# A change to a kernel

A Trainium2 kernel in Tile. Each change is traced through the code before it is run; then its result is given, and at the end why.

## The inputs

From the reference program:

~~~python
D_MODEL = 1024
BATCH = 1
SEQ = 1024
DEPTH = 1
ATT_HEADS = 4
ATT_QK_DIM = 64
ATT_V_DIM = 2 * ATT_QK_DIM
ATT_WIDTH = ATT_HEADS * ATT_V_DIM
Q_BLOCK = 128
NEG_LOGIT = -1e30
REL_BUCKETS = 32
REL_MAX_DIST = 128
LRU_WIDTH = 512
LRU_BLOCKS = 8
LRU_BLOCK_W = LRU_WIDTH // LRU_BLOCKS
LRU_CONV = 4
LRU_C = 8.0
SC_WIDTH = 512
SC_CONV = 3
CF_WIDTH = 512
CF_CONV = 31
N_BRANCH = 4
BRANCH_WIDTH = 512
FFN_HIDDEN = -(-8 * D_MODEL // (3 * 256)) * 256
PLE_DIM = 256
EPS = 1e-6
IN_WIDTHS = (ATT_WIDTH, ATT_WIDTH, ATT_WIDTH,
             LRU_WIDTH, LRU_WIDTH,
             SC_WIDTH, SC_WIDTH, SC_WIDTH,
             CF_WIDTH, CF_WIDTH,
             N_BRANCH * D_MODEL)
IN_TOTAL = sum(IN_WIDTHS)
kernel_name = "hybrid_parallel_gated_mixers"
_first_inputs = setup_inputs
_narrow_inputs = setup_inputs
~~~

The reference program's inputs, by name, type and shape:

~~~text
x: float32 [1, 1024, 1024]
p: float32 [1, 1, 1024, 256]
rel_bias: float32 [32, 4]
g_pre_mix: float32 [1, 1024]
w_in: float32 [1, 1024, 9216]
att_lambda: float32 [1, 4, 64]
att_subnorm_g: float32 [1, 128]
lru_conv_w: float32 [1, 4, 512]
lru_conv_b: float32 [1, 512]
lru_wa: float32 [1, 8, 64, 64]
lru_ba: float32 [1, 8, 64]
lru_wx: float32 [1, 8, 64, 64]
lru_bx: float32 [1, 8, 64]
lru_lambda: float32 [1, 512]
sc_conv_w: float32 [1, 3, 512]
cf_conv_w: float32 [1, 31, 512]
cf_conv_b: float32 [1, 512]
cf_ln_g: float32 [1, 512]
cf_ln_b: float32 [1, 512]
gate_b: float32 [1, 4, 1024]
w_branch: float32 [1, 4, 512, 1024]
w_o: float32 [1, 1024, 1024]
g_post_mix: float32 [1, 1024]
g_pre_ffn: float32 [1, 1024]
w_ffn_in: float32 [1, 1024, 5632]
w_ffn_out: float32 [1, 2816, 1024]
g_post_ffn: float32 [1, 1024]
w_ple_in: float32 [1, 256, 1024]
g_ple: float32 [1, 1024]
w_ple_gate: float32 [1, 1024, 1024]
~~~

## The kernel

This version passes the check below.

~~~python
import math
from contextlib import ExitStack
import numpy as np
import concourse.bass as bass
import concourse.tile as tile
from concourse import mybir
from concourse.masks import make_identity
from concourse._compat import with_exitstack
F32 = mybir.dt.float32
F32R = mybir.dt.float32r
AF = mybir.ActivationFunctionType
ALU = mybir.AluOpType
AX = mybir.AxisListType.X
P = 128
S = 1024
D = 1024
NK = D // P
NT = S // P
HF = 512
HEADS = 4
BW = 512
NB = BW // P
HID = 2816
CF_K = 31
LAG = 2
NF = HID // P
EPS = 1e-6
LAM_INIT = 0.8 - 0.6 * math.exp(0.0)
C_Q, C_K, C_V, C_LX, C_LG, C_SB, C_SC, C_SX, C_CA, C_CG, C_GATE = [512 * i for i in range(11)]
MASKED = -8e30
U_BUFS, T_BUFS, T2_BUFS, RAW_BUFS, W_BUFS = 38, 6, 8, 2, 2
@with_exitstack
def tile_hybrid_layer(ctx: ExitStack, tc: tile.TileContext, a):
    nc = tc.nc
    x = a["x"][0]
    w_in = a["w_in"][0]
    w_br = a["w_branch"][0]
    cpool = ctx.enter_context(tc.tile_pool(name="cpool", bufs=1))
    up = ctx.enter_context(tc.tile_pool(name="up", bufs=U_BUFS))
    tp = ctx.enter_context(tc.tile_pool(name="tp", bufs=T_BUFS))
    t2 = ctx.enter_context(tc.tile_pool(name="t2", bufs=T2_BUFS))
    wp = ctx.enter_context(tc.tile_pool(name="wp", bufs=W_BUFS))
    gp = ctx.enter_context(tc.tile_pool(name="gp", bufs=2))
    sp = ctx.enter_context(tc.tile_pool(name="sp", bufs=4))
    dram = ctx.enter_context(tc.tile_pool(name="dram", bufs=1, space=bass.MemoryType.DRAM))
    serial = [0]
    def nm(s):
        serial[0] += 1
        return f"{s}_{serial[0]}"
    def utile(shape, dt, s):
        return up.tile(shape, dt, tag="u", name=nm(s))
    def ttile(n, s):
        return tp.tile([P, n], F32, tag="t", name=nm(s))
    def t2tile(s, dt=F32, shape=None):
        return t2.tile(shape or [P, HF], dt, tag="t2", name=nm(s))
    def stile(n, s):
        return sp.tile([P, n], F32, tag=f"s{n}", name=nm(s))
    def split(dst_hi, dst_lo, src, eng=None):
        nc.scalar.activation(dst_hi, src, AF.Copy)
        (eng or nc.vector).tensor_sub(dst_lo, src, dst_hi.bitcast(F32))
    ident = cpool.tile([P, P], F32, name="ident")
    make_identity(nc, ident)
    misc = cpool.tile([P, 16], F32, name="misc")
    eps_t, warm, sub_g, neglam, sp8, nsp8 = [misc[:, i:j] for i, j in ((0, 1), (1, 2), (2, 3), (3, 4), (4, 8), (8, 12))]
    nc.vector.memset(eps_t, EPS)
    nc.scalar.activation(warm, eps_t, AF.Sqrt)
    def bcast(ap, n, s, eng=None):
        g = utile([P, n], F32, s)
        (eng or nc.scalar).dma_start(g, ap.broadcast_to([P, n]))
        return g
    def rms_scale(ss, n):
        r = stile(1, "rms")
        nc.scalar.activation(r, ss, AF.Sqrt, scale=1.0 / n, bias=eps_t)
        o = stile(1, "rstd")
        nc.vector.reciprocal(o, r)
        return o
    def sumsq(src, junk):
        ss = stile(1, "ss")
        nc.scalar.activation(junk, src, AF.Square, accum_out=ss)
        return ss
    class HalfT:
        def __init__(self, s):
            self.hi = [[utile([P, 2, HF], F32R, s + "h") for _ in range(4)] for _ in range(2)]
            self.lo = [[utile([P, 2, HF], F32R, s + "l") for _ in range(4)] for _ in range(2)]
        def part(self, tab, k, c0, n):
            h = c0 // HF
            return tab[h][k // 2][:, k % 2, c0 - h * HF:c0 - h * HF + n]
        def his(self, k, c0, n):
            return self.part(self.hi, k, c0, n)
        def los(self, k, c0, n):
            return self.part(self.lo, k, c0, n)
    def transpose_in(pool, tag, src, dst, t):
        h, c0 = t // 4, (t % 4) * P
        for b in range(2):
            ps = pool.tile([P, HF], F32, tag=tag, name=nm("tr"))
            for j in range(4):
                k = 4 * b + j
                nc.tensor.transpose(ps[:, j * P:(j + 1) * P], src[:, k * P:(k + 1) * P], ident)
            v = ps.rearrange("p (g j c) -> p g j c", g=2, j=2)
            for g in range(2):
                hi = dst.hi[h][2 * b + g][:, :, c0:c0 + P]
                lo = dst.lo[h][2 * b + g][:, :, c0:c0 + P]
                split(hi, lo, v[:, g])
    def load_w(src, nk=NK, eng=None):
        raw = wp.tile([P, NK, P], F32, tag="raw", name=nm("raw"), bufs=RAW_BUFS)
        nc.sync.dma_start(raw[:, :nk, :], src.rearrange("(k p) c -> p k c", p=P))
        hi = wp.tile([P, NK, P], F32R, tag="whi", name=nm("whi"))
        lo = wp.tile([P, NK, P], F32R, tag="wlo", name=nm("wlo"))
        split(hi[:, :nk, :], lo[:, :nk, :], raw[:, :nk, :], eng)
        return hi, lo
    def load_row_w(src, shape, eng=None):
        raw = wp.tile(shape, F32, tag="raw", name=nm("raw"), bufs=RAW_BUFS)
        nc.sync.dma_start(raw, src)
        hi = wp.tile(shape, F32R, tag="whi", name=nm("whi"))
        lo = wp.tile(shape, F32R, tag="wlo", name=nm("wlo"))
        split(hi, lo, raw, eng)
        return hi, lo
    def load_row(src, shape, eng=None):
        raw = wp.tile(shape, F32, tag="raw", name=nm("raw"), bufs=RAW_BUFS)
        nc.sync.dma_start(raw, src)
        hi = utile(shape, F32R, "rwh")
        lo = utile(shape, F32R, "rwl")
        split(hi, lo, raw, eng)
        return hi, lo
    def mm3(ps, triples, start=True, stop=True):
        n = len(triples)
        for i, (lh, ll, rh, rl) in enumerate(triples):
            nc.tensor.matmul(ps, lhsT=lh, rhs=rh, start=start and i == 0, stop=False)
            nc.tensor.matmul(ps, lhsT=lh, rhs=rl, start=False, stop=False)
            nc.tensor.matmul(ps, lhsT=ll, rhs=rh, start=False, stop=stop and i == n - 1)
    def run(steps):
        for f in steps:
            f()
    mm_pools = [ctx.enter_context(tc.tile_pool(name="pmmA", bufs=2, space=bass.MemoryType.PSUM))]
    mm_next = [0]
    def mmtile(s):
        mm_next[0] += 1
        return mm_pools[mm_next[0] // 2 % len(mm_pools)].tile([P, HF], F32, tag="mm", name=nm(s))
    psA = ExitStack()
    pta = psA.enter_context(tc.tile_pool(name="ptaA", bufs=2, space=bass.MemoryType.PSUM))
    psc = psA.enter_context(tc.tile_pool(name="pscA", bufs=2, space=bass.MemoryType.PSUM))
    ed = dram.tile([S, D], F32, name="ed")
    def embed():
        w, pT = [], {}
        def turn(h):
            if not w:
                w.extend(load_row_w(a["w_ple_in"][0][k * P:(k + 1) * P, :], [P, D], nc.gpsimd) for k in range(2))
            hi, lo = utile([P, 2, HF], F32R, "pTh"), utile([P, 2, HF], F32R, "pTl")
            for t in range(2):
                pt = t2tile("pt").rearrange("p (u c) -> p u c", u=2)
                r0 = h * HF + t * 256
                nc.sync.dma_start(pt, a["p"][0, 0, r0:r0 + 256, :].rearrange("(u p) c -> p u c", p=P))
                ps = mmtile("trp")
                for k in range(2):
                    for u in range(2):
                        nc.tensor.transpose(ps[:, (2 * k + u) * P:(2 * k + u + 1) * P], pt[:, u, k * P:(k + 1) * P], ident)
                split(hi[:, :, t * 256:(t + 1) * 256], lo[:, :, t * 256:(t + 1) * 256],
                      ps.rearrange("p (k c) -> p k c", k=2))
            pT[h] = hi, lo
        def group(t, c):
            hi, lo = pT[t // 4]
            ts, cs = slice((t % 4) * P, (t % 4 + 1) * P), slice(c * HF, (c + 1) * HF)
            pe = mmtile("pe")
            mm3(pe, [(hi[:, k, ts], lo[:, k, ts], w[k][0][:, cs], w[k][1][:, cs]) for k in range(2)])
            e = t2tile("e")
            nc.scalar.activation(e, pe, AF.Copy)
            nc.scalar.dma_start(ed[t * P:(t + 1) * P, cs], e)
        steps = []
        for h in range(2):
            steps.append(lambda h=h: turn(h))
            steps += [lambda t=t, c=c: group(t, c) for t in range(4 * h, 4 * h + 4) for c in range(2)]
        return steps
    v_hl = {}
    def load_v(b, load, eng=None):
        c = C_V + b * 256
        return [load(w_in[q * 512:(q + 1) * 512, c:c + 256].rearrange("(k p) c -> p k c", p=P), [P, 4, 256], eng)
                for q in range(2)]
    def proj_v(b, t, wv):
        if t % 2 == 0:
            v_hl[b, t // 2] = utile([P, 2, 2, 2, P], F32R, "vhl")
        ps = mmtile("pv")
        mm3(ps[:, 0:256], [(hT.his(k, t * P, P), hT.los(k, t * P, P), wv[k // 4][0][:, k % 4, :],
                            wv[k // 4][1][:, k % 4, :]) for k in range(NK)])
        v = v_hl[b, t // 2][:, t % 2]
        split(v[:, :, 0, :], v[:, :, 1, :], ps[:, 0:256].rearrange("p (h c) -> p h c", c=P))
    def proj(col, evac, eng=None):
        w = []
        ps = {}
        def step(h, part):
            if not w:
                w.extend(load_w(w_in[:, col:col + P], eng=eng))
            hi, lo = w
            if part == 0:
                ps[h] = mmtile("pz")
            ks = range(part * 4, part * 4 + 4)
            mm3(ps[h], [(hi[:, k, :], lo[:, k, :], hT.his(k, h * HF, HF), hT.los(k, h * HF, HF)) for k in ks],
                part == 0, part == 1)
            if part == 1:
                evac(h, ps[h])
        return [lambda h=h, part=part: step(h, part) for h in range(2) for part in range(2)]
    def proj_qk(h, eng=None):
        qs, kh, kl = [None] * 2, [None] * 2, [None]
        own = (slice(0, 64), slice(64, P))
        def evac_q(half, ps):
            s = slice(half * HF, (half + 1) * HF)
            for m in range(2):
                if half == 0:
                    qs[m] = utile([P, S], F32R, "qs")
                r, o = own[m], own[1 - m]
                nc.scalar.activation(qs[m][r, s], ps[r], AF.Copy)
                nc.vector.tensor_sub(qs[m][o, s], ps[r], qs[m][r, s].bitcast(F32))
        def evac_k(half, ps):
            s = slice(half * HF, (half + 1) * HF)
            for m in range(2):
                if half == 0:
                    kh[m] = utile([P, S], F32R, "kh")
                    if m == 1:
                        kl[0] = utile([P, S], F32R, "kl")
            for m in range(2):
                r, o = own[m], own[1 - m]
                nc.scalar.activation(kh[m][r, s], ps[r], AF.Copy)
                nc.scalar.activation(kh[m][o, s], ps[r], AF.Copy)
                nc.vector.tensor_sub(kl[0][r, s], ps[r], kh[m][r, s].bitcast(F32))
        return (qs, kh, kl), proj(C_Q + h * P, evac_q, eng) + proj(C_K + h * P, evac_k, eng)
    def head(h, qk):
        q_st, k_hi, k_lo = qk
        state = {}
        s1a = cpool.tile([P, NT], F32, name=f"s1a_{h}")
        ssa = cpool.tile([P, NT], F32, name=f"ssa_{h}")
        def scores(i):
            W = (i + 1) * P
            near = min(W, 256)
            qs = slice(i * P, (i + 1) * P)
            def score(ps, m, c0, c1):
                r = slice(m * 64, (m + 1) * 64)
                nc.tensor.matmul(ps, lhsT=q_st[m][:, qs], rhs=k_hi[m][:, c0:c1], start=True, stop=False)
                nc.tensor.matmul(ps, lhsT=q_st[m][r, qs], rhs=k_lo[0][r, c0:c1], start=False, stop=True)
            b8 = bias8[:, h, 256 - near:256]
            ss = stile(1, "sums")
            pm = []
            def soft(row, mx, m):
                p = ttile(S, "prob")
                nc.scalar.activation(p[:, :W], row, AF.Exp, bias=mx, scale=0.125,
                                     accum_out=s1a[:, i:i + 1] if m == 0 else ss)
                pm.append(p)
            if W <= HF:
                sc = psc.tile([P, 2, HF], F32, tag="sc", name=nm("sc"))
                for m in range(2):
                    score(sc[:, m, :W], m, 0, W)
                nv = sc[:, :, W - near:W]
                nc.vector.tensor_add(nv, nv, b8[:, None, :].broadcast_to([P, 2, near]))
                mx = stile(2, "mx")
                nc.vector.tensor_reduce(mx, sc[:, :, :W], axis=AX, op=ALU.max)
                nc.vector.tensor_scalar(mx, mx, -0.125, None, op0=ALU.mult)
                for m in range(2):
                    soft(sc[:, m, :W], mx[:, m:m + 1], m)
            else:
                for m in range(2):
                    sc = psc.tile([P, 2, HF], F32, tag="sc", name=nm("sc"))
                    score(sc[:, 0, S - W:HF], m, 0, W - HF)
                    score(sc[:, 1, :], m, W - HF, W)
                    row = sc.rearrange("p b c -> p (b c)")[:, S - W:S]
                    nc.vector.tensor_add(row[:, W - near:W], row[:, W - near:W], b8)
                    mx = stile(1, "mx")
                    nc.vector.tensor_reduce(mx, row, axis=AX, op=ALU.max)
                    nc.vector.tensor_scalar(mx, mx, -0.125, None, op0=ALU.mult)
                    soft(row, mx, m)
            rs = stile(1, "rs")
            nc.vector.reciprocal(rs, ss)
            ratio = stile(1, "ratio")
            nc.vector.tensor_scalar(ratio, rs, s1a[:, i:i + 1], neglam, op0=ALU.mult, op1=ALU.mult)
            nc.vector.scalar_tensor_tensor(pm[0][:, :W], in0=pm[1][:, :W], scalar=ratio, in1=pm[0][:, :W],
                                           op0=ALU.mult, op1=ALU.add)
            return pm[0]
        def turn(i, p):
            out = []
            for g0 in range(0, i + 1, 4):
                n = min(4, i + 1 - g0)
                ps = pta.tile([P, HF], F32, tag="ta", name=nm("ptr"))
                for j in range(n):
                    nc.tensor.transpose(ps[:, j * P:(j + 1) * P], p[:, (g0 + j) * P:(g0 + j + 1) * P], ident)
                th = t2tile("pth", F32R)
                tl = t2tile("ptl", F32R)
                split(th[:, :n * P], tl[:, :n * P], ps[:, :n * P])
                out += [(th[:, j * P:(j + 1) * P], tl[:, j * P:(j + 1) * P]) for j in range(n)]
            return out
        def weigh(i, pt):
            av = pta.tile([P, HF], F32, tag="ta", name=nm("av"))
            for kb, (ph, pl) in enumerate(pt):
                v = v_hl[h // 2, kb // 2][:, kb % 2, h % 2]
                nc.tensor.matmul(av[:, 0:256], lhsT=ph, rhs=v, start=kb == 0, stop=False)
                nc.tensor.matmul(av[:, 0:256], lhsT=pl, rhs=v, start=False, stop=kb == i)
            if i == 0:
                state["o"] = utile([P, NT, P], F32, "oall")
            o = state["o"][:, i, :]
            nc.scalar.activation(o, av[:, 0:P], AF.Copy)
            nc.vector.tensor_add(o, o, av[:, P:256])
            junk = t2tile("junk")
            nc.scalar.activation(junk[:, 0:P], o, AF.Square, accum_out=ssa[:, i:i + 1])
        def finish():
            oall = state["o"]
            r1 = stile(8, "r1")
            nc.vector.reciprocal(r1, s1a)
            f = stile(8, "f")
            nc.vector.tensor_mul(f, ssa, r1)
            nc.vector.tensor_mul(f, f, r1)
            nc.scalar.activation(f, f, AF.Sqrt, scale=1.0 / P, bias=eps_t)
            f2 = stile(8, "f2")
            nc.vector.reciprocal(f2, f)
            nc.vector.tensor_mul(f2, f2, r1)
            nc.vector.tensor_mul(oall, oall, f2[:, :, None].broadcast_to([P, NT, P]))
            y = utile([P, S], F32, "ya")
            for b in range(2):
                ps = pta.tile([P, HF], F32, tag="ta", name=nm("otr"))
                for j in range(4):
                    nc.tensor.transpose(ps[:, j * P:(j + 1) * P], oall[:, 4 * b + j, :], ident)
                nc.scalar.activation(y[:, b * HF:(b + 1) * HF], ps, AF.Copy, scale=sub_g)
            return y
        return scores, turn, weigh, finish
    def attention(qk, fills):
        heads, y, ended = {}, [], 0
        def scores(n):
            h, i = divmod(n, NT)
            if i == 0:
                heads[h] = head(h, qk[h])
            return heads[h][0](i)
        prob = {0: scores(0)}
        for n in range(HEADS * NT):
            h, i = divmod(n, NT)
            done, todo = fills[h]
            if n + 1 < HEADS * NT:
                prob[n + 1] = scores(n + 1)
            pt = heads[h][1](i, prob.pop(n))
            if i < done:
                run(todo[len(todo) * i // done:len(todo) * (i + 1) // done])
            heads[h][2](i, pt)
            if i == 1 and h > 0:
                y.append(heads[h - 1][3]())
        y.append(heads[HEADS - 1][3]())
        return y
    merged = [None] * NK
    mT = []
    def gates(b, y, first=False, last=False, between=None):
        if last:
            mT.append(HalfT("mT"))
        for d in range(NK):
            gh, gl = load_w(w_in[:, C_GATE + b * D + d * P:C_GATE + b * D + (d + 1) * P])
            bh, bl = load_w(w_br[b][:, d * P:(d + 1) * P], NB)
            if first:
                merged[d] = utile([P, S], F32, "mrg")
            gs = []
            for h in range(2):
                pg = mmtile("pg")
                mm3(pg, [(gh[:, k, :], gl[:, k, :], hT.his(k, h * HF, HF), hT.los(k, h * HF, HF)) for k in range(NK)])
                g = gp.tile([P, HF], F32, tag="g", name=nm("gate"))
                nc.scalar.activation(g, pg, AF.Sigmoid, bias=gvec[:, b * NK + d:b * NK + d + 1])
                gs.append(g)
            for h in range(2):
                s = slice(h * HF, (h + 1) * HF)
                g = gs[h]
                pb = mmtile("pb")
                mm3(pb, [(bh[:, k, :], bl[:, k, :], y[k][0][:, s], y[k][1][:, s]) for k in range(NB)])
                if first:
                    nc.vector.tensor_mul(merged[d][:, s], pb, g)
                else:
                    nc.vector.tensor_mul(g, pb, g)
                    nc.vector.tensor_add(merged[d][:, s], merged[d][:, s], g)
                if last:
                    split(mT[0].his(d, h * HF, HF), mT[0].los(d, h * HF, HF), merged[d][:, s])
                if between is not None:
                    between(2 * d + h)
    def conv(c, src, name, bias, j, K, t0, n, ops=None):
        def tap(k):
            sh = K - 1 - k
            a0 = max(t0, sh)
            if a0 >= t0 + n:
                return
            o = c[:, a0 - t0:n]
            nc.vector.scalar_tensor_tensor(o, in0=src[:, a0 - sh:t0 + n - sh], scalar=cv(name, j, k), in1=o,
                                           op0=ALU.mult, op1=ALU.add)
        def first():
            if bias is None:
                nc.vector.tensor_scalar(c, src[:, t0:t0 + n], cv(name, j, K - 1), None, op0=ALU.mult)
            else:
                nc.vector.tensor_scalar(c, src[:, t0:t0 + n], cv(name, j, K - 1), cv(bias, j),
                                        op0=ALU.mult, op1=ALU.add)
        return [first] + [lambda k=k: tap(k) for k in range(K - 1)]
    cf_u = []
    def cf_proj():
        def tile_steps(j):
            sg = []
            def evac_g(h, ps):
                if h == 0:
                    cf_u.append(utile([P, S], F32, "cfu"))
                g = t2tile("cfg")
                nc.scalar.activation(g, ps, AF.Sigmoid)
                sg.append(g)
            def evac_a(h, ps):
                nc.vector.tensor_mul(cf_u[j][:, h * HF:(h + 1) * HF], ps, sg[h])
            return proj(C_CG + j * P, evac_g, nc.gpsimd) + proj(C_CA + j * P, evac_a, nc.gpsimd)
        return sum([tile_steps(j) for j in range(NB)], [])
    def cf_norm(c):
        y, rstd = [], []
        for h in range(2):
            s = slice(h * HF, (h + 1) * HF)
            sm = t2tile("sum")
            nc.vector.tensor_add(sm, c[0][:, s], c[1][:, s])
            for j in range(2, NB):
                nc.vector.tensor_add(sm, sm, c[j][:, s])
            mu = pta.tile([P, HF], F32, tag="ta", name=nm("mu"))
            nc.tensor.matmul(mu, lhsT=ones, rhs=sm, start=True, stop=True)
            var = pta.tile([P, HF], F32, tag="tr", name=nm("var"))
            sv = t2tile("sumsq")
            for j in range(NB):
                nc.vector.tensor_sub(c[j][:, s], c[j][:, s], mu)
                sq = t2tile("sq") if j else sv
                nc.scalar.activation(sq, c[j][:, s], AF.Square)
                if j:
                    nc.vector.tensor_add(sv, sv, sq)
            nc.tensor.matmul(var, lhsT=ones, rhs=sv, start=True, stop=True)
            sd = t2tile("sd")
            nc.scalar.activation(sd, var, AF.Sqrt, bias=eps_t)
            r = t2tile("rstd")
            nc.vector.reciprocal(r, sd)
            rstd.append(r)
        for j in range(NB):
            y.append((utile([P, S], F32R, "cyh"), utile([P, S], F32R, "cyl")))
            for h in range(2):
                s = slice(h * HF, (h + 1) * HF)
                nc.vector.tensor_mul(c[j][:, s], c[j][:, s], rstd[h])
                nc.scalar.activation(c[j][:, s], c[j][:, s], AF.Silu, scale=cv("cf_ln_g", j), bias=cv("cf_ln_b", j))
                split(y[j][0][:, s], y[j][1][:, s], c[j][:, s])
        return y
    def lru():
        bds = utile([P, 2, NB, P], F32, "bd")
        nc.gpsimd.memset(bds, 0.0)
        for n, name in enumerate(("lru_wa", "lru_wx")):
            wv = a[name][0].rearrange("(j two) i o -> two i j o", two=2)
            for e in range(2):
                nc.scalar.dma_start(bds[e * 64:(e + 1) * 64, n, :, e * 64:(e + 1) * 64], wv[e])
        bdh, bdl = utile([P, 2, NB, P], F32R, "bdh"), utile([P, 2, NB, P], F32R, "bdl")
        split(bdh, bdl, bds)
        ys = []
        def proj_tile(j):
            zx = ttile(S, "lzx")
            def evac_x(h, ps):
                nc.scalar.activation(zx[:, h * HF:(h + 1) * HF], ps, AF.Copy)
            run(proj(C_LX + j * P, evac_x))
            gl = []
            def evac_g(h, ps):
                g = t2tile("lgelu")
                nc.scalar.activation(g, ps, AF.Gelu_apprx_tanh)
                gl.append(g)
            run(proj(C_LG + j * P, evac_g))
            return zx, gl
        def recur(j, zx, gl):
            y = utile([P, S], F32, "ly")
            ys.append(y)
            xc = ttile(S, "lxc")
            r, ig, a2 = [ttile(S, nmx) for nmx in ("lr", "li", "la2")]
            xs = [[t2tile("lxs", F32R) for _ in range(2)] for _ in range(2)]
            hv = [slice(0, HF), slice(HF, S)]
            run(conv(xc, zx, "lru_conv_w", "lru_conv_b", j, 4, 0, S))
            for h in range(2):
                split(xs[h][0], xs[h][1], xc[:, hv[h]])
                for n, dst, bias, tag in ((0, r, "lru_ba", "ta"), (1, ig, "lru_bx", "tr")):
                    ps = pta.tile([P, HF], F32, tag=tag, name=nm("pr"))
                    mm3(ps, [(bdh[:, n, j, :], bdl[:, n, j, :], xs[h][0], xs[h][1])])
                    nc.scalar.activation(dst[:, hv[h]], ps, AF.Sigmoid, bias=cv(bias, j))
            nc.vector.tensor_mul(xc, ig, xc)
            nc.scalar.activation(ig, r, AF.Tanh, scale=sp8[:, j:j + 1])
            nc.scalar.activation(r, r, AF.Exp, scale=nsp8[:, j:j + 1])
            nc.scalar.activation(a2, r, AF.Square)
            nc.vector.scalar_tensor_tensor(a2, in0=a2, scalar=1.0, in1=ig, op0=ALU.add, op1=ALU.mult)
            nc.scalar.activation(a2, a2, AF.Sqrt)
            nc.vector.tensor_mul(xc, xc, a2)
            nc.vector.tensor_tensor_scan(zx, r, xc, 0.0, ALU.mult, ALU.add)
            for h in range(2):
                nc.vector.tensor_mul(y[:, hv[h]], gl[h], zx[:, hv[h]])
        cur = proj_tile(0)
        for j in range(1, NB):
            nxt = proj_tile(j)
            recur(j - 1, *cur)
            cur = nxt
        return ys, lambda: recur(NB - 1, *cur)
    def sconv(ys):
        def tile_steps(j):
            cx = ttile(S, "scx")
            y = utile([P, S], F32, "sy")
            ys.append(y)
            cs = []
            def evac_c(h, ps):
                c = t2tile("scc")
                nc.scalar.activation(c, ps, AF.Copy)
                cs.append(c)
            def evac_x(h, ps):
                nc.vector.tensor_mul(cx[:, h * HF:(h + 1) * HF], ps, cs[h])
            def evac_b(h, ps):
                c = t2tile("scv")
                run(conv(c, cx, "sc_conv_w", None, j, 3, h * HF, HF))
                nc.vector.tensor_mul(y[:, h * HF:(h + 1) * HF], ps, c)
            return proj(C_SC + j * P, evac_c) + proj(C_SX + j * P, evac_x) + proj(C_SB + j * P, evac_b)
        return [lambda j=j: tile_steps(j) for j in range(NB)]
    def split_all(ys):
        out = []
        for y in ys:
            hi, lo = utile([P, S], F32R, "ysh"), utile([P, S], F32R, "ysl")
            for h in range(2):
                s = slice(h * HF, (h + 1) * HF)
                split(hi[:, s], lo[:, s], y[:, s])
            out.append((hi, lo))
        return out
    def load_x(t):
        xt = utile([P, D], F32, "xt")
        nc.sync.dma_start(xt, x[t * P:(t + 1) * P, :])
        return xt
    ps = psc.tile([P, HF], F32, tag="sc", name=nm("warm"))
    for _ in range(32):
        nc.tensor.transpose(ps[:, 0:P], ident, ident)
    xts = [load_x(0)]
    g_bc = bcast(a["g_pre_mix"], D, "g_pre_mix", nc.sync)
    tab = cpool.tile([P, 8], F32, name="tab")
    nc.scalar.dma_start(tab[0:32, 0:4], a["rel_bias"])
    nc.scalar.dma_start(tab[0:32, 4:8], a["rel_bias"][31:32, :].broadcast_to([32, 4]))
    hot = t2tile("hot")
    nc.scalar.dma_start(hot[0:32, 0:384], a["bucket_hot"])
    xts += [load_x(t) for t in range(1, 4)]
    rows = t2tile("rows")
    nc.vector.memset(rows, 0.0)
    rows2 = t2tile("rows2")
    nc.vector.memset(rows2[:, :P], 0.0)
    hT = HalfT("hT")
    qk = {}
    qk[0], st = proj_qk(0)
    wv = None
    for t in range(NT):
        xt = xts[t]
        xn = ttile(D, "xn")
        r = rms_scale(sumsq(xt, xn), D)
        for c in range(2 if t == 0 else 1):
            cs = slice(c * HF, (c + 1) * HF) if t == 0 else slice(0, D)
            nc.vector.scalar_tensor_tensor(xn[:, cs], in0=xt[:, cs], scalar=r, in1=g_bc[:, cs], op0=ALU.mult, op1=ALU.mult)
        transpose_in(pta, "ta", xn, hT, t)
        if t == 0:
            wv = load_v(0, load_row)
        if t == 1:
            xts += [load_x(u) for u in range(4, NT)]
        if t >= 1:
            proj_v(0, t - 1, wv)
        if t == 5:
            run(st[0:2] + st[4:6])
    proj_v(0, NT - 1, wv)
    run(st[2:4] + st[6:8])
    tdf = stile(4, "tdf")
    nc.vector.tensor_sub(tdf[0:32], tab[0:32, 0:4], tab[0:32, 4:8])
    nc.vector.tensor_scalar(tdf[0:32], tdf[0:32], 8.0, None, op0=ALU.mult)
    trep = t2tile("trep").rearrange("p (h c) -> p h c", c=P)
    nc.vector.tensor_copy(trep[0:32], tdf[0:32, :, None].broadcast_to([32, HEADS, P]))
    bscr = dram.tile([P, HEADS, 384], F32, name="bscr")
    for g in range(2):
        rv = ttile(768, "rv").rearrange("p (h c) -> p h c", c=384)
        nc.vector.memset(rv[:, :, 256:384], MASKED)
        ps = psc.tile([P, 2, HF], F32, tag="sc", name=nm("pb"))
        for u in range(2):
            nc.tensor.matmul(ps[:, u, 0:256], lhsT=trep[0:32, 2 * g + u, :], rhs=hot[0:32, 0:256], start=True, stop=True)
        nc.vector.tensor_copy(rv[:, :, 0:256], ps[:, :, 0:256])
        nc.scalar.dma_start(bscr[:, 2 * g:2 * g + 2, :], rv)
    bias8 = utile([P, HEADS, 256], F32, "bias8")
    skew = bass.AP(tensor=bscr.tensor, offset=bscr.offset + 127, ap=[[HEADS * 384 - 1, P], [384, HEADS], [1, 256]])
    nc.scalar.dma_start(bias8, skew)
    vecs = [("lru_conv_w", 4), ("lru_conv_b", 1), ("lru_ba", 1), ("lru_bx", 1), ("lru_lambda", 1),
            ("sc_conv_w", 3), ("cf_conv_w", 31), ("cf_conv_b", 1), ("cf_ln_g", 1), ("cf_ln_b", 1)]
    pos, r0 = {}, 0
    for name, n in vecs:
        src = a[name]
        if name in ("lru_ba", "lru_bx"):
            src = src.rearrange("o b w -> o (b w)")
        elif n > 1:
            src = src[0]
        nc.scalar.dma_start(rows[r0:r0 + n, :], src)
        pos[name] = r0
        r0 += n
    NV = r0
    nc.scalar.dma_start(rows2[0:32, 0:P], a["gate_b"][0].rearrange("b (d c) -> (b d) c", c=P))
    nc.scalar.dma_start(rows2[32:33, 0:P], a["att_subnorm_g"])
    cvec = cpool.tile([P, 4, NV], F32, name="cvec")
    ps = psc.tile([P, HF], F32, tag="sc", name=nm("tr"))
    for j in range(4):
        nc.tensor.transpose(ps[:, j * P:(j + 1) * P], rows[:, j * P:(j + 1) * P], ident)
    nc.vector.tensor_copy(cvec, ps.rearrange("p (j c) -> p j c", c=P)[:, :, 0:NV])
    gvec = cpool.tile([P, 33], F32, name="gvec")
    ps = psc.tile([P, HF], F32, tag="sc", name=nm("tr"))
    nc.tensor.transpose(ps[:, 0:P], rows2[:, 0:P], ident)
    nc.vector.tensor_copy(gvec, ps[:, 0:33])
    nc.vector.tensor_scalar(sub_g, gvec[:, 32:33], 1.0 - LAM_INIT, None, op0=ALU.mult)
    def cv(name, j, k=0):
        return cvec[:, j, pos[name] + k:pos[name] + k + 1]
    lv = t2tile("lv")
    nc.scalar.dma_start(lv[:, 0:256], a["att_lambda"].rearrange("o f d -> o (f d)").broadcast_to([P, 256]))
    lq = t2tile("lq")
    lv4 = lv[:, 0:256].rearrange("p (f d) -> p f d", d=64)
    lq2 = lq[:, 0:128].rearrange("p (f d) -> p f d", d=64)
    nc.vector.tensor_mul(lq2, lv4[:, 0::2, :], lv4[:, 1::2, :])
    lsum = stile(2, "lsum")
    nc.vector.tensor_reduce(lsum, lq2, axis=AX, op=ALU.add)
    lexp = stile(2, "lexp")
    nc.scalar.activation(lexp, lsum, AF.Exp)
    nc.vector.tensor_scalar(neglam, lexp[:, 1:2], lexp[:, 0:1], LAM_INIT, op0=ALU.subtract, op1=ALU.subtract)
    lam4 = cvec[:, :, pos["lru_lambda"]]
    z = stile(4, "z")
    nc.vector.tensor_scalar(z, lam4, -1.0, None, op0=ALU.mult)
    za = stile(4, "za")
    nc.vector.tensor_tensor(za, lam4, z, op=ALU.min)
    ez = stile(4, "ez")
    nc.scalar.activation(ez, za, AF.Exp)
    den = stile(4, "den")
    nc.vector.tensor_scalar(den, ez, 2.0, None, op0=ALU.add)
    q4 = stile(4, "q4")
    nc.vector.reciprocal(q4, den)
    at = cpool.tile([P, 4], F32, name="at")
    nc.vector.tensor_mul(at, ez, q4)
    at2 = cpool.tile([P, 4], F32, name="at2")
    nc.vector.tensor_mul(at2, at, at)
    ser = cpool.tile([P, 4], F32, name="ser")
    nc.vector.memset(ser, 1.0 / 19.0)
    for d in (17, 15, 13, 11, 9, 7, 5, 3, 1):
        nc.vector.tensor_mul(ser, ser, at2)
        nc.vector.tensor_scalar(ser, ser, 1.0 / d, None, op0=ALU.add)
    nc.vector.tensor_mul(ser, ser, at)
    zp = stile(4, "zp")
    nc.vector.tensor_scalar(zp, z, 0.0, 0.5, op0=ALU.max, op1=ALU.mult)
    nc.vector.tensor_add(ser, ser, zp)
    nc.vector.tensor_scalar(sp8, ser, 16.0, None, op0=ALU.mult)
    nc.vector.tensor_scalar(nsp8, ser, -16.0, None, op0=ALU.mult)
    ones = cpool.tile([P, P], F32, name="ones")
    nc.vector.memset(ones, 1.0 / BW)
    fills = []
    for h in range(1, HEADS):
        qk[h], f = proj_qk(h, nc.gpsimd)
        fills.append([7, f])
    cfp = cf_proj()
    fills.append([8, [lambda i=i: cf_early(i) for i in range(24)]])
    wv1 = []
    cf, taps = [], []
    def conv_some(n):
        while n > 0:
            if not taps:
                if len(cf) == NB:
                    return
                j = len(cf)
                cf.append(utile([P, S], F32, "cfc"))
                taps.extend(conv(cf[j], cf_u[j], "cf_conv_w", "cf_conv_b", j, CF_K, 0, S))
            taps.pop(0)()
            n -= 1
    def cf_early(i):
        cfp[8 + i]()
        conv_some(1)
    def step_v(t):
        if t == 0:
            wv1.extend(load_v(1, load_row_w, nc.gpsimd))
        proj_v(1, t, wv1)
    fills[0][1] += embed()
    fills[1][1] += [lambda t=t: step_v(t) for t in range(NT)]
    fills[2][1] += cfp[:8]
    y_att = attention(qk, fills)
    psA.close()
    psB = ExitStack()
    mm_pools.append(psB.enter_context(tc.tile_pool(name="pmmB", bufs=2, space=bass.MemoryType.PSUM)))
    mm_next[0] = -1
    pta = psB.enter_context(tc.tile_pool(name="ptaB", bufs=2, space=bass.MemoryType.PSUM))
    gates(0, split_all(y_att), first=True, between=lambda n: conv_some(4))
    y_sc = []
    steps = [st for f in sconv(y_sc)[:3] for st in f()]
    for st in steps:
        st()
        conv_some(1)
    conv_some(NB * CF_K)
    y_cf = cf_norm(cf)
    run(sconv(y_sc)[3]())
    gates(3, y_cf)
    y_sc = split_all(y_sc)
    y_lru, lru_end = lru()
    gates(2, y_sc, between=lambda n: lru_end() if n == 1 else None)
    gates(1, split_all(y_lru), last=True)
    wo = [load_row(a["w_o"][0][k * P:(k + 1) * P, :], [P, D]) for k in range(NK)]
    g_post = bcast(a["g_post_mix"], D, "g_post_mix")
    g_pre = bcast(a["g_pre_ffn"], D, "g_pre_ffn")
    x1d = dram.tile([S, D], F32, name="x1d")
    m = mT[0]
    h2T = HalfT("h2T")
    for t in range(NT):
        ts = slice(t * P, (t + 1) * P)
        xt = ttile(D, "xres")
        nc.sync.dma_start(xt, x[ts, :])
        ss2 = stile(2, "ss2")
        pss = []
        for c in range(2):
            cs = slice(c * HF, (c + 1) * HF)
            ps = mmtile("po")
            mm3(ps, [(m.his(k, t * P, P), m.los(k, t * P, P), wo[k][0][:, cs], wo[k][1][:, cs]) for k in range(NK)])
            junk = t2tile("junk")
            nc.scalar.activation(junk, ps, AF.Square, accum_out=ss2[:, c:c + 1])
            pss.append(ps)
        ss = stile(1, "ss")
        nc.vector.tensor_add(ss, ss2[:, 0:1], ss2[:, 1:2])
        r = rms_scale(ss, D)
        for c in range(2):
            cs = slice(c * HF, (c + 1) * HF)
            o = t2tile("on")
            nc.vector.scalar_tensor_tensor(o, in0=pss[c], scalar=r, in1=g_post[:, cs], op0=ALU.mult, op1=ALU.mult)
            nc.vector.tensor_add(xt[:, cs], xt[:, cs], o)
        nc.sync.dma_start(x1d[ts, :], xt)
        hn = ttile(D, "hn")
        r = rms_scale(sumsq(xt, hn), D)
        nc.vector.scalar_tensor_tensor(hn, in0=xt, scalar=r, in1=g_pre, op0=ALU.mult, op1=ALU.mult)
        transpose_in(pta, "tr", hn, h2T, t)
    acc = [None] * NT
    w1 = a["w_ffn_in"][0]
    w2 = a["w_ffn_out"][0]
    chunks = [list(range(c, min(c + 2, NF))) for c in range(0, NF, 2)]
    def ffn_in(f):
        gh, gl = load_w(w1[:, f * P:(f + 1) * P])
        uh, ul = load_w(w1[:, HID + f * P:HID + (f + 1) * P])
        hh = utile([P, S], F32R, "fh")
        hl = utile([P, S], F32R, "fl")
        for h in range(2):
            s = slice(h * HF, (h + 1) * HF)
            pg = mmtile("fg")
            mm3(pg, [(gh[:, k, :], gl[:, k, :], h2T.his(k, h * HF, HF), h2T.los(k, h * HF, HF)) for k in range(NK)])
            g = t2tile("fsilu")
            nc.scalar.activation(g, pg, AF.Silu)
            pu = mmtile("fu")
            mm3(pu, [(uh[:, k, :], ul[:, k, :], h2T.his(k, h * HF, HF), h2T.los(k, h * HF, HF)) for k in range(NK)])
            nc.vector.tensor_mul(g, pu, g)
            split(hh[:, s], hl[:, s], g)
        return hh, hl
    def ffn_out(ci, hid, wts):
        first, last = ci == 0, ci == len(chunks) - 1
        n = len(hid)
        for t in range(NT):
            ts = slice(t * P, (t + 1) * P)
            if first:
                acc[t] = utile([P, D], F32, "acc")
            for c in range(2):
                cs = slice(c * HF, (c + 1) * HF)
                ps = pta.tile([P, HF], F32, tag="tr" if c == 1 and not last else "ta", name=nm("fo"))
                mm3(ps, [(hid[i][0][:, ts], hid[i][1][:, ts], wts[i][0][:, cs], wts[i][1][:, cs]) for i in range(n)])
                if first:
                    nc.scalar.activation(acc[t][:, cs], ps, AF.Copy)
                else:
                    nc.vector.tensor_add(acc[t][:, cs], acc[t][:, cs], ps)
            if last:
                if t < 2:
                    wpg.extend(load_row(a["w_ple_gate"][0][k * P:(k + 1) * P, :], [P, D]) for k in range(4 * t, 4 * t + 4))
                ffn_post(t)
                if t >= LAG:
                    ple(t - LAG)
        if last:
            for t in range(NT - LAG, NT):
                ple(t)
    h3 = []
    def ffn_post(t):
        ts = slice(t * P, (t + 1) * P)
        x1 = ttile(D, "x1")
        nc.sync.dma_start(x1, x1d[ts, :])
        hn = ttile(D, "hn3")
        r = rms_scale(sumsq(acc[t], hn), D)
        nc.vector.scalar_tensor_tensor(acc[t], in0=acc[t], scalar=r, in1=g_post2, op0=ALU.mult, op1=ALU.mult)
        nc.vector.tensor_add(acc[t], acc[t], x1)
        r = rms_scale(sumsq(acc[t], hn), D)
        nc.vector.scalar_tensor_tensor(hn, in0=acc[t], scalar=r, in1=g_ple, op0=ALU.mult, op1=ALU.mult)
        hh = utile([P, NK, P], F32R, "h3h")
        hl = utile([P, NK, P], F32R, "h3l")
        for b in range(2):
            ps = pta.tile([P, HF], F32, tag="tr", name=nm("tr3"))
            for j in range(4):
                k = 4 * b + j
                nc.tensor.transpose(ps[:, j * P:(j + 1) * P], hn[:, k * P:(k + 1) * P], ident)
            v = ps.rearrange("p (j c) -> p j c", c=P)
            split(hh[:, 4 * b:4 * b + 4, :], hl[:, 4 * b:4 * b + 4, :], v)
        h3.append((hh, hl))
    out = a["out"][0]
    def ple(t):
        ts = slice(t * P, (t + 1) * P)
        hh, hl = h3[t]
        e = ttile(D, "e")
        nc.sync.dma_start(e, ed[ts, :])
        cuts = [0, HF, D] if t < NT - 1 else [0, HF, HF + 256, D]
        for c0, c1 in zip(cuts, cuts[1:]):
            cs, n = slice(c0, c1), c1 - c0
            pg = mmtile("pgate")[:, :n]
            mm3(pg, [(hh[:, k, :], hl[:, k, :], wpg[k][0][:, cs], wpg[k][1][:, cs]) for k in range(NK)])
            g = t2tile("pgs")[:, :n]
            nc.scalar.activation(g, pg, AF.Sigmoid)
            nc.vector.tensor_mul(g, e[:, cs], g)
            nc.vector.tensor_add(acc[t][:, cs], acc[t][:, cs], g)
            nc.sync.dma_start(out[ts, cs], acc[t][:, cs])
    pend = None
    for ci, fs in enumerate(chunks):
        hid = [ffn_in(fs[0])]
        if pend is not None:
            ffn_out(*pend)
        hid += [ffn_in(f) for f in fs[1:]]
        wts = [load_row(w2[f * P:(f + 1) * P, :], [P, D]) for f in fs]
        pend = (ci, hid, wts)
    g_post2 = bcast(a["g_post_ffn"], D, "g_post_ffn")
    g_ple = bcast(a["g_ple"], D, "g_ple")
    wpg = []
    ffn_out(*pend)
    psB.close()
_INS = ["x", "p", "rel_bias", "g_pre_mix", "w_in", "att_lambda", "att_subnorm_g", "lru_conv_w", "lru_conv_b",
        "lru_wa", "lru_ba", "lru_wx", "lru_bx", "lru_lambda", "sc_conv_w", "cf_conv_w", "cf_conv_b", "cf_ln_g",
        "cf_ln_b", "gate_b", "w_branch", "w_o", "g_post_mix", "g_pre_ffn", "w_ffn_in", "w_ffn_out", "g_post_ffn",
        "w_ple_in", "g_ple", "w_ple_gate"]
def bucket_hot():
    n = 255 - np.arange(384)
    nf = np.maximum(n, 1).astype(np.float32)
    large = 16 + (np.log(nf / np.float32(16)) / np.float32(math.log(8.0)) * np.float32(16)).astype(np.int32)
    b = np.where(n < 16, n, np.minimum(large, 31))
    return ((np.arange(32)[:, None] == b[None, :]) & (n >= 0)[None, :]).astype(np.float32)
def kernel(**inputs):
    import concourse.bacc as _bacc
    from concourse.bass_utils import run_bass_kernel_spmd as _run
    nc = _bacc.Bacc("TRN2", target_bir_lowering=False, num_devices=1, dynamic_dma_scratch_size=1024)
    arrays, aps = {}, {}
    for name in _INS:
        arr = np.ascontiguousarray(inputs[name])
        arrays[f"in_{name}_dram"] = arr
        aps[name] = nc.dram_tensor(f"in_{name}_dram", arr.shape, mybir.dt.from_np(arr.dtype), kind="ExternalInput").ap()
    hot = bucket_hot()
    arrays["bucket_hot_dram"] = hot
    aps["bucket_hot"] = nc.dram_tensor("bucket_hot_dram", hot.shape, F32, kind="ExternalInput").ap()
    aps["out"] = nc.dram_tensor("out_0_dram", (1, S, D), F32, kind="ExternalOutput").ap()
    with tile.TileContext(nc) as tc:
        tile_hybrid_layer(tc, aps)
    r = _run(nc, [arrays], core_ids=[0])
    return r.results[0]["out_0_dram"]
~~~

## The check

Each version is built for the chip and then run in the instruction-level simulator with its race detector on. The run must end, and the outputs must be finite and agree with the reference within bounds. A version can fail by a data race, a semaphore race, a deadlock, NaN or inf, wrong values, a read of memory that it has not written, or a refusal by the build. The simulator fills memory that was never written with NaN and refuses most reads of bytes that still belong to an earlier tile. Tile gives a tile its slot at its first write; tiles of one tag take their slots in the order in which the code first writes them, while other ready work may be reordered; a deadlock over slots is found when the kernel is built.

## Change 1, to the kernel above

~~~diff
--- before.py
+++ after.py
@@ -659,7 +659,8 @@
         if t == 0:
             wv1.extend(load_v(1, load_row_w, nc.gpsimd))
         proj_v(1, t, wv1)
-    fills[0][1] += embed()
+    em = embed()
+    fills[0][1][:] = fills[0][1][:4] + em[:1] + fills[0][1][4:] + em[1:]
     fills[1][1] += [lambda t=t: step_v(t) for t in range(NT)]
     fills[2][1] += cfp[:8]
     y_att = attention(qk, fills)
~~~

### Trace

1. The diff has one hunk. It names the list from `embed()` as `em` and reorders `fills[0][1]`. No instruction, shape or semaphore line is added or removed. The moved step is `turn(0)`. It touches the tags `raw`, `whi` and `wlo` (pool `wp`, 2 slots each), `u`, `t2` and `mm` (pool `pmmA`, 2 slots).

2. Contents of the list. `fills[0][1]` is `f` from `proj_qk(1, nc.gpsimd)`, which is `proj(C_Q + h * P, ...) + proj(C_K + h * P, ...)`. Each `proj` gives four steps, (h, part) = (0,0), (0,1), (1,0), (1,1). Call them Q0–Q3 and K0–K3. `embed()` gives 2 × (1 + 8) = 18 steps: T0, G0–G7, T1, G8–G15.
Old order: Q0–Q3, K0–K3, T0, G0–G7, T1, G8–G15.
New order: Q0–Q3, T0, K0–K3, G0–G7, T1, G8–G15.
Both have 26 steps. The slice assignment keeps the same list object, so `attention` reads the new order.

3. Chunks. With `done` = 7, the bounds `26*i//7` are 0, 3, 7, 11, 14, 18, 22, 26.
i=0: Q0–Q2. i=1: Q3, T0, K0, K1. i=2: K2, K3, G0, G1. i=3: G2–G4. i=4: G5–G7, T1. i=5: G8–G11. i=6: G12–G15.
Head 1 first reads `qk[1]` in `scores(8)`, traced at n=7. K3 is traced at n=2, so `kh` and `kl` are filled before that read.

4. Does T0 split an open accumulation? Q3 is part 1 with `stop` set and it calls `evac`. K0 opens a new `mmtile("pz")`. T0's two `mmtile("trp")` tiles lie between closed groups, and each is released by its `split`. At i=1 the `mm` sequence is pz(Q, half 1), trp, trp, pz(K, half 0), and never needs more than two live tiles.

5. Who reads the tiles T0 loads? `turn` runs `w.extend(load_row_w(... [P, D], nc.gpsimd) for k in range(2))`. `load_row_w` allocates `hi = wp.tile(shape, F32R, tag="whi", ...)` and `lo = wp.tile(shape, F32R, tag="wlo", ...)`. `W_BUFS` = 2, so T0 writes two `whi` and two `wlo` tiles and fills both tags. Q's weights are last read in Q3, before T0, so those slots do come free for T0. `turn` never reads `w`. The readers are in `group`: `w[k][0][:, cs], w[k][1][:, cs]) for k in range(2)`. Every one of G0–G15 reads all four tiles, so they are released only after G15.

6. Next on these tags is K0: `if not w: w.extend(load_w(w_in[:, col:col + P], eng=eng))`. This allocates a third `whi` and a third `wlo`. Its `split` writes `hi`, which needs a `whi` slot, so it waits for G15's matmuls. In the old order K3 had finished with its weights before T0, and the next `whi` write came in `fills[1]`, after G15. The new order places this write inside the lifetime of the embed weights.

7. Can G0–G15 run ahead of K0–K3 and free the slot? Ready work may be reordered, but tiles of one tag are first written in code order. `group` takes `pe = mmtile("pe")`. During attention `mm_pools` holds only `pmmA`, so `mm_next[0] // 2 % len(mm_pools)` is 0 and all these tiles share tag `mm`. The code order there is trp, trp, pz(K0), pz(K2), pe(G0), …, pe(G15). The first write of pz(K0) is `nc.tensor.matmul(ps, lhsT=lh, rhs=rh, start=...)` with `lh = hi[:, 0, :]`, K's `whi` tile. pe(G0) cannot be first written before that matmul.

8. The cycle:
- The write of K's `hi` waits for a `whi` slot.
- The slot waits for the release of an embed weight tile, which waits for G15's `mm3`.
- G15's `mm3` is the first write of an `mm` tile ordered after pz(K0).
- The first write of pz(K0) reads K's `hi`.
No link depends on timing, so every schedule meets it. Tag `wlo` runs short of a slot in the same way. Tag `u` gives a further link: T1's `pTh`, needed by G8–G15, is first written after the `kh` tiles of `evac_k` in K1.

9. Remaining places. Tag `raw` has 2 slots. Each embed raw tile is released by its own `split` in T0, so K's DMA can land, and only the `split` blocks. T0's `pTh` and `pTl` (two `u` tiles) are now written before the three K tiles instead of after them. The peak count by G0 is unchanged. `pT[0]` is set in T0, before G0 reads it. `ed` is written by the same G steps and read in `ple`. Pool sizes do not change, and no operand is new.

10. Weighing. The one fault found is the slot cycle of step 8, between tags `whi`/`wlo` and `mm`. It is certain under the first-write order within a tag. A deadlock over slots is found when the kernel is built, so it comes before any simulated access. The forecast is a deadlock reported at build.

Verdict before the run: it deadlocks (chance of passing: 4 in 100).

### Result

The version deadlocked.

~~~text
DeadlockException: Deadlock detected!
Tile whi_180_1027 (needed by I-1029, InstActivation from kernel.py::59) is waiting for a slot of tag 'whi' of pool 'wp' (bufs=2); all of that tag's slots are held by whi_168_995, whi_171_1001.
Tile raw_367_1800 (needed by I-1801, InstDMACopy from kernel.py::106) is waiting for a slot of tag 'raw' of pool 'wp' (bufs=2); all of that tag's slots are held by raw_179_1025, raw_329_1641.
If the tiles on a line above must be live at the same time, raise bufs= for their tag or give some of them another tag.
  line 835, in kernel: with tile.TileContext(nc) as tc:
~~~

## Trying a fix

Step 8 found this cycle. `whi_180_1027` is K's `hi`, blocked at its `split`; `whi_168_995` and `whi_171_1001` are the embed weights. `raw_179_1025` is K's raw tile, so the raw line follows. Loading `w` at the first `group`, after K3, keeps T0 early.

~~~diff
--- before.py
+++ after.py
@@ -144,6 +144,4 @@
         w, pT = [], {}
         def turn(h):
-            if not w:
-                w.extend(load_row_w(a["w_ple_in"][0][k * P:(k + 1) * P, :], [P, D], nc.gpsimd) for k in range(2))
             hi, lo = utile([P, 2, HF], F32R, "pTh"), utile([P, 2, HF], F32R, "pTl")
             for t in range(2):
@@ -159,4 +157,6 @@
             pT[h] = hi, lo
         def group(t, c):
+            if not w:
+                w.extend(load_row_w(a["w_ple_in"][0][k * P:(k + 1) * P, :], [P, D], nc.gpsimd) for k in range(2))
             hi, lo = pT[t // 4]
             ts, cs = slice((t % 4) * P, (t % 4 + 1) * P), slice(c * HF, (c + 1) * HF)
~~~

The `raw`, `whi` and `wlo` tiles return to their passing order: Q, K, embed, then `fills[1]`. T0 stays between Q3 and K0 and uses only `u`, `t2` and `mm` tiles. Counting `hT`, values, `bias8`, two heads, `oall` and both `pT` pairs gives about 36 of 38 `u` slots. The remaining risk is an unseen slot order, which seems small because `pT[0]` needs nothing from K. Chance of passing: 95 in 100.

The patched version passed the check.

The run confirms that the order builds and gives correct values in the simulator; the patched version was not run on a chip. The patch cures the fault: the two weight loads now follow K3. It gives up a part of the change, since only the loads of `p`, the transposes and the splits of T0 stay early. Both hunks form one move and were tested together. The printed code shows no second place to mend.

## Why change 1 failed

The deciding rule is the check's: tiles of one tag are first written in the order of the code, so a blocked first write holds back the later ones of its tag. Before the change, K3 had ended the reads of K's weights before `turn(0)` loaded the embed weights, and the next `whi` write came after the last `group`.

On a chip. The build stops while the instructions are being ordered, so no program exists and nothing reaches a chip.

The trace in hindsight. The forecast was right. Steps 5 to 8 decided it, and they hold. The message confirms the blocked tile, written by an activation. It does not name the `mm` link, which follows from the code, and it does not list `wlo`. Step 9 expected K's DMA to land, and `raw_179_1025` does hold a slot; the trace did not foresee the later `raw` wait. By a count of the names, `raw_329_1641` and `raw_367_1800` are the Q and K loads of `proj_qk(2, nc.gpsimd)`, queued behind the same block. The patched version shows that `turn(0)` may stand before K0 once the embed weights are loaded after K3.

To carry over. When a step that loads weights is moved earlier, find the last reader of those tiles and count the tiles of the same tag, from the moved ones on, that are first written before that reader, against `bufs`. If the count exceeds `bufs`, check whether that reader is ordered behind the blocked write, for example through the data, through a wait for a slot or through the order of first writes in any tag.
